# A change to a kernel

A Trainium2 kernel in raw Bass. Each change is traced through the code before it is run; then its result is given, and at the end why.

## The inputs

From the reference program:

~~~python
D_MODEL = 1024
BATCH = 1
SEQ = 512
DEPTH = 1
ATTN_GROUPS = ((128, 1), (512, 4), (2048, 16))
N_ATTN_GROUPS = len(ATTN_GROUPS)
ATTN_HEADS_PER_GROUP = 4
ATTN_HEAD_DIM = 128
ATTN_WIDTH = N_ATTN_GROUPS * ATTN_HEADS_PER_GROUP * ATTN_HEAD_DIM
ATTN_OUT_WIDTH = ATTN_HEADS_PER_GROUP * ATTN_HEAD_DIM
ROPE_THETA = 500000.0
ROPE_DIM = ATTN_HEAD_DIM // 4
MLSTM_HEADS = 4
MLSTM_WIDTH = D_MODEL
MLSTM_HEAD_DIM = MLSTM_WIDTH // MLSTM_HEADS
MLSTM_CHUNK = 64
CONV_WIDTH = 4
N_EXPERTS = 32
TOP_K = 4
D_FF = D_MODEL
SWIGLU_LIMIT = 7.0
SWIGLU_ALPHA = 1.702
MOE_BLOCK = 128
RMS_EPS = 1e-5
LN_EPS = 1e-5
IN_SPLIT_SIZES = (ATTN_WIDTH, ATTN_WIDTH, ATTN_WIDTH,
                  MLSTM_WIDTH, MLSTM_WIDTH, MLSTM_WIDTH,
                  MLSTM_WIDTH,
                  MLSTM_HEADS, MLSTM_HEADS,
                  D_MODEL, D_MODEL)
D_IN = sum(IN_SPLIT_SIZES)
kernel_name = 'hybrid_dilated_attn_mlstm_moe_block'
_drawn_inputs = setup_inputs
def setup_inputs(seed: int = 0) -> dict:
    key = jax.random.key(seed)
    ks = jax.random.split(key, 20)
    f32 = jnp.float32
    nrm = lambda k, shp: jax.random.normal(k, shp, f32)
    H = MLSTM_HEADS
    b_i = 0.1 * nrm(ks[5], (DEPTH, H))
    b_f = jnp.linspace(3.0, 6.0, H, dtype=f32)[None, :] + 0.1 * nrm(ks[6], (DEPTH, H))
    return {
        'x': nrm(ks[0], (BATCH, SEQ, D_MODEL)),
        'positions': (jnp.arange(SEQ, dtype=jnp.int32)[None, :]
                      + jax.random.randint(ks[1], (BATCH, 1), 0, 4096, dtype=jnp.int32)),
        'g_mix': 1.0 + 0.05 * nrm(ks[2], (DEPTH, D_MODEL)),
        'w_in': nrm(ks[3], (DEPTH, D_MODEL, D_IN)) * D_MODEL ** -0.5,
        'conv_qk': nrm(ks[4], (DEPTH, CONV_WIDTH, 2 * MLSTM_WIDTH)) * CONV_WIDTH ** -0.5,
        'b_if': jnp.concatenate([b_i, b_f], axis=-1),
        'g_mlstm_norm': 1.0 + 0.05 * nrm(ks[7], (DEPTH, MLSTM_WIDTH)),
        'w_attn_out': nrm(ks[8], (DEPTH, ATTN_OUT_WIDTH, D_MODEL)) * ATTN_OUT_WIDTH ** -0.5,
        'w_mlstm_out': nrm(ks[9], (DEPTH, MLSTM_WIDTH, D_MODEL)) * MLSTM_WIDTH ** -0.5,
        'w_mix_out': nrm(ks[10], (DEPTH, D_MODEL, D_MODEL)) * D_MODEL ** -0.5,
        'g_ffn': 1.0 + 0.05 * nrm(ks[11], (DEPTH, D_MODEL)),
        'w_router': nrm(ks[12], (DEPTH, D_MODEL, N_EXPERTS)) * D_MODEL ** -0.5,
        'b_router': 0.01 * nrm(ks[13], (DEPTH, N_EXPERTS)),
        'w_gate_up': nrm(ks[14], (DEPTH, N_EXPERTS, D_MODEL, 2 * D_FF)) * D_MODEL ** -0.5,
        'b_gate_up': 0.02 * nrm(ks[15], (DEPTH, N_EXPERTS, 2 * D_FF)),
        'w_down': nrm(ks[16], (DEPTH, N_EXPERTS, D_FF, D_MODEL)) * D_FF ** -0.5,
        'b_down': 0.02 * nrm(ks[17], (DEPTH, N_EXPERTS, D_MODEL)),
        'g_final': 1.0 + 0.05 * nrm(ks[18], (D_MODEL,)),
    }
def setup_inputs(seed=0):
    import zlib
    import numpy as np
    out = dict(_drawn_inputs(seed))
    spreads = {}
    factors = {'b_gate_up': 5.289, 'b_down': 6.091}
    for name, (base, spread) in spreads.items():
        noise = np.random.default_rng([zlib.crc32(name.encode()), seed]).standard_normal(out[name].shape)
        drawn = base * np.exp(spread * noise) if base else spread * noise
        out[name] = __import__('jax').numpy.asarray(drawn.astype(out[name].dtype))
    for name, factor in factors.items():
        out[name] = (out[name] * factor).astype(out[name].dtype)
    return out
~~~

## The kernel

This version passes the check below. Parts that the changes do not touch are left out, as marked.

~~~python
from contextlib import ExitStack
import numpy as np
# ... lines 3 to 8 stand in the diff
ALU = mybir.AluOpType
ACT = mybir.ActivationFunctionType
AX = mybir.AxisListType
P = 128
BANK = 512
NEG = -1.0e30
# ... lines 15 to 22 left out
DMA = 16
# ... lines 24 to 26 left out
        self.eng, self.sem, self.total, self.base, self.n = eng, sem, 0, 0, 0
    def begin(self, turn, per_turn):
        self.total += self.n
        self.per, self.base, self.n = per_turn, self.total + turn * per_turn, 0
# ... lines 31 to 33 left out
        self.base, self.n = self.total, 0
    def mark(self, ins):
        self.n += 1
        ins.then_inc(self.sem, 1)
    def settle(self):
        self.eng.wait_ge(self.sem, self.base + self.n)
    def step(self, ins):
        self.mark(ins)
        self.settle()
class Region:
    def __init__(self, nc, start, end):
        self.nc, self.at, self.end = nc, start, end
    def tensor(self, name, shape, dt=F32):
        size = 1
        for n in shape[1:]:
            size *= n
        size = -(-size * (2 if dt == BF16 else 4) // 32) * 32
        assert self.at + size <= self.end, f"{name}: {self.at + size} of {self.end}"
        t = self.nc.alloc_sbuf_tensor_at(name, shape, dt, offset=self.at)
        self.at += size
        return t
def hybrid_block(nc, x, positions, g_mix, w_in, conv_qk, b_if, g_mlstm_norm, w_attn_out, w_mlstm_out, w_mix_out,
                 g_ffn, w_router, b_router, w_gate_up, b_gate_up, w_down, b_down, g_final, out):
    _, T, D = x.shape
    NT = T // P
    KD = D // P
    E = w_router.shape[2]
    F = w_down.shape[2]
    F2 = 2 * F
    H = 4
    G = 3
    DH = 128
    MDH = D // H
    QK_SCALE = float(DH) ** -0.5
    MK_SCALE = float(MDH) ** -0.5
    TAPS = conv_qk.shape[1]
    CT = 2 * D // P
    ROT = DH // 4
# ... lines 72 to 80 left out
    def chunked(w):
        return w.rearrange("(k p) n -> p k n", p=P)
    w_in_v, wa_v, wm_v, wmix_v = chunked(w_in[0]), chunked(w_attn_out[0]), chunked(w_mlstm_out[0]), chunked(w_mix_out[0])
    gu_v = w_gate_up[0].rearrange("e (k p) n -> p e k n", p=P)
    dn_v = w_down[0].rearrange("e (k p) n -> p e k n", p=P)
    x_v = x[0].rearrange("(i p) d -> p i d", p=P)
    out_v = out[0].rearrange("(i p) d -> p i d", p=P)
    xn_rows = nc.dram_tensor("xn_rows", (T, D), F32).ap()
    y_rows = nc.dram_tensor("y_rows", (T * TOP_K, D), F32).ap()
# ... lines 90 to 110 stand in the diff
    attT = mixed.tensor("attT", [P, H, T])
    memT = mixed.tensor("memT", [P, KD, T])
    mem = Region(nc, mixed.at, mixed.end)
    raw = mem.tensor("raw", [P, 4, T + TAPS - 1])
# ... lines 115 to 117 left out
    VN = MDH + 2
    vN = mem.tensor("vN", [P, NT, VN])
    wexp = mem.tensor("wexp", [P, NT, T])
    AT = mem.tensor("AT", [P, NT, T])
# ... lines 122 to 125 left out
    cmask = mem.tensor("cmask", [P, P])
# ... lines 127 to 137 left out
    pre.tensor("skip_to_wexp", [P, 4 * (T + TAPS - 1) + 8 * T + 2 * T + NT * VN])
    wif = pre.tensor("wif", [P, KD, 64])
    gat = pre.tensor("gat", [64, 3, T])
    ce = pre.tensor("ce", [64, T])
# ... lines 142 to 150 stand in the diff
    vh = att.tensor("vh", [P, G, NT, P])
    SC = T + 2 * P
    sm = att.tensor("sm", [P, 2, SC])
    pr = att.tensor("pr", [P, 2, SC])
# ... lines 155 to 166 stand in the diff
    rcos = masks.tensor("rcos", [ROT, T])
    rsin = masks.tensor("rsin", [ROT, T])
    start = Region(nc, pre.at, mixed.end)
    vrow = start.tensor("vrow", [88, P])
    frow = start.tensor("frow", [1, 2, P])
# ... lines 172 to 177 stand in the diff
    ex = Region(nc, keep.at + RING, nc.sbuf_usable_end)
    xg = ex.tensor("xg", [P, D])
# ... lines 180 to 216 left out
    with ctx:
        ps = ctx.enter_context(nc.psum_tensor("ps", [P, 8, BANK], F32))
        def sem(name):
            return ctx.enter_context(nc.semaphore(name))
# ... lines 221 to 227 stand in the diff
            sem(n) for n in ("x_square", "x_var", "x_std", "xw_ready", "xw_used", "xnT_ready"))
        vecT_done, angle_ready, sines_ready, m4_ready = (
            sem(n) for n in ("vecT_done", "angle_ready", "sines_ready", "m4_ready"))
        m4_made, sines_done, num_out = sem("m4_made"), sem("sines_done"), sem("num_out")
        gate_mm, gate_abs, gate_ln, gate_rows, gate_T, gate_cols, nmb_mm, nmb_ready = (
            sem(n) for n in ("gate_mm", "gate_abs", "gate_ln", "gate_rows", "gate_T", "gate_cols", "nmb_mm", "nmb_ready"))
        w_used, proj_out = sem("w_used"), sem("proj_out")
        conv_ready, qk_ready, cols_ready, wexp_ready, mv_T, vN_ready, at_mm, at_ready, num_mm, hvar_ready, hstd_ready, hn_ready, hn_T, mem_ready = (
            sem(n) for n in ("conv_ready", "qk_ready", "cols_ready", "wexp_ready", "mv_T", "vN_ready", "at_mm", "at_ready",
                             "num_mm", "hvar_ready", "hstd_ready", "hn_ready", "hn_T", "mem_ready"))
# ... lines 238 to 240 left out
        sg_ready, merged, mix_mm, h_ready = (sem(n) for n in ("sg_ready", "merged", "mix_mm", "h_ready"))
        h_square, h_var, h_std, hw_ready, hw_used, xn2T_ready, lg_mm, top_ready, gk_ready, memb_ready, pos_mm, tbl_ready = (
            sem(n) for n in ("h_square", "h_var", "h_std", "hw_ready", "hw_used", "xn2T_ready", "lg_mm",
                             "top_ready", "gk_ready", "memb_ready", "pos_mm", "tbl_ready"))
        late_tables, bias_ready, flag_ready, slot_ready = (sem(n) for n in ("late_tables", "bias_ready", "flag_ready", "slot_ready"))
        gu_in = [sem(f"gu_in{s}") for s in range(KD)]
        dn_in = [sem(f"dn_in{s}") for s in range(KD // 2)]
        gu_used, dn_used, te_ready, sel_ready, meta_mm, meta_ready, gathered, xg_T, xT_ready, up_read, gt_ready, sg_ready2, act_ready, act_T, actT_ready, gcur_ready, y_ready, y_stored = (
            sem(n) for n in ("gu_used", "dn_used", "te_ready", "sel_ready", "meta_mm", "meta_ready", "gathered", "xg_T", "xT_ready",
                             "up_read", "gt_ready", "sg_ready2", "act_ready", "act_T", "actT_ready", "gcur_ready", "y_ready", "y_stored"))
        all_stored, gfin_in, f_sum, f_square, f_var, f_std, o_ready, o_stored = (
            sem(n) for n in ("all_stored", "gfin_in", "f_sum", "f_square", "f_var", "f_std", "o_ready", "o_stored"))
# ... lines 253 to 259 stand in the diff
        MRG0 = ATT0 + N_ATT * H
        MIX0 = MRG0 + N_MRG * (KD // 2)
        def mem_cols(h):
# ... lines 263 to 268 stand in the diff
        gfin = dnw[:, 0, :]
# ... lines 270 to 276 left out
        def _(sp):
# ... lines 278 to 281 left out
            for i in range(NT):
                nc.sync.dma_start(hres[:, i, :], x_v[:, i, :]).then_inc(x_in[i], DMA)
            nc.sync.dma_start(bcol[0:H, :], b_if[:, 0:H].rearrange("a h -> h a")).then_inc(bif_in, DMA)
            nc.sync.dma_start(bcol[32:32 + H, :], b_if[:, H:2 * H].rearrange("a h -> h a")).then_inc(bif_in, DMA)
# ... lines 286 to 330 stand in the diff
            def load_gu(e, s):
                nc.sync.dma_start(guw[:, s, :], gu_v[:, bass.ds(e, 1), s, :].rearrange("p a n -> p (a n)")).then_inc(gu_in[s], DMA)
            def load_dn(e, s):
                nc.sync.dma_start(dnw[:, 2 * s:2 * s + 2, :],
                                  dn_v[:, bass.ds(e, 1), 2 * s:2 * s + 2, :].rearrange("p a k n -> p (a k) n")).then_inc(dn_in[s], DMA)
# ... lines 336 to 346 stand in the diff
                load_gu(1, s)
            with sp.Fori(2, E) as e:
                before = sp.snap(e - 1)
                for s in range(KD):
                    sp.wait_ge(gu_used, KD * (e - 1) + s + 1)
# ... lines 352 to 378 left out
        def _(pool):
            own = Chain(pool, pool_step)
            g = nc.gpsimd
            def table(name, ins):
                ins.then_inc(tables, 1)
                pool.wait_ge(tables, made[name])
# ... lines 385 to 396 left out
            table("rows", g.affine_select(out=head_sel[:], in_=head_sel[:], compare_op=ALU.not_equal, fill=1.0, base=0,
                                  pattern=[[-1, H], [0, P]], channel_multiplier=1))
            table("raw", g.memset(raw[:, :, 0:TAPS - 1], 0.0))
# ... lines 400 to 415 stand in the diff
                                     pattern=[[1, NT], [-1, T]], channel_multiplier=NT))
            own.step(g.affine_select(out=m0, in_=m0, compare_op=ALU.is_ge, fill=NEG, base=WINDOW0,
                                     pattern=[[-1, NT], [1, T]], channel_multiplier=-NT))
            own.step(g.affine_select(out=m1, in_=m1, compare_op=ALU.is_ge, fill=NEG, base=0,
                                     pattern=[[0, NT], [-1, P]], channel_multiplier=1))
# ... lines 421 to 430 stand in the diff
                                         pattern=[[-1, E], [0, P]], channel_multiplier=1))
# ... lines 432 to 440 stand in the diff
            own.step(g.iota(tokf[:, 0, :], pattern=[[P, NT]], base=-ABSENT, channel_multiplier=1,
                            allow_small_or_imprecise_dtypes=True))
            own.step(g.iota(tokf[:, 1, :], pattern=[[TOP_K * P, NT]], base=-ABSENT, channel_multiplier=TOP_K,
                            allow_small_or_imprecise_dtypes=True))
# ... lines 445 to 503 left out
        def _(pe):
            mm, tr = nc.tensor.matmul, nc.tensor.transpose
            pe.wait_ge(tables, made["ident"])
            pe.wait_ge(vec_in, 4 * DMA)
            tr(ps[:, 7, 0:88], vrow[:, :], ident[0:88, 0:88]).then_inc(vecT_done, 1)
# ... lines 509 to 515 stand in the diff
                        pe.wait_ge(done, 2 * (i - 2) + b + 1)
                    for k in range(4):
# ... lines 518 to 539 stand in the diff
                for i in range(NT):
                    last = tr(ps[:, 5, i * 64:(i + 1) * 64], ce[:, i * P:(i + 1) * P], ident[0:64, 0:64])
                last.then_inc(gate_T, 1)
# ... lines 543 to 587 left out
            def att_head(h):
                for j in range(N_ATT):
# ... lines 590 to 596 stand in the diff
                        src = avraw[:, g, i * P:(i + 1) * P] if g == 0 else avraw[:, g, i:T:NT]
                        last = tr(ps[:, (6, 7, 5)[g], i * P:(i + 1) * P], src, ident[:])
                    last.then_inc(av_T, 1)
# ... lines 600 to 611 left out
                for r in range(NT):
# ... lines 613 to 626 left out
                    for m in range(6):
                        v = vh[:, 0, m, :] if m < NT else vh[:, m - NT + 1, r, :]
                        last = mm(ps[:, r % 2, 0:P], v, pT[:, m, :], start=(m == 0), stop=(m == 5))
                    last.then_inc(pv_mm, 1)
            if STOP >= 3:
                att_head(0)
                with pe.Fori(1, H) as h:
# ... lines 634 to 645 stand in the diff
            pe.wait_ge(mem_ready, 2 * H)
            merge_step(0)
            with pe.Fori(1, KD // 2) as b:
                merge_step(b)
            pe.wait_ge(merged, KD)
            for i in range(NT):
                for n in range(2):
                    if i >= 2:
# ... lines 654 to 674 stand in the diff
            for i in range(NT):
                for j in range(i):
                    mm(ps[:, 5, i * E:(i + 1) * E], onesb[:], memb[:, j, :], start=(j == 0), stop=False)
                mm(ps[:, 5, i * E:(i + 1) * E], tri[:], memb[:, i, :], start=(i == 0), stop=True)
            for j in range(NT):
                last = mm(ps[:, 5, NT * E:(NT + 1) * E], onesb[:], memb[:, j, :], start=(j == 0), stop=(j == NT - 1))
# ... lines 681 to 757 left out
        def _(sc):
# ... lines 759 to 763 left out
            def std(n, ready, done):
                sc.wait_ge(ready, 1)
                a(ssq[:, n, :], ssq[:, n, :], ACT.Sqrt).then_inc(done, 1)
            for i in range(NT):
                if i:
# ... lines 769 to 786 stand in the diff
                    sc.wait_ge(sines_done, 1)
                    for n in range(H):
                        sc.wait_ge(nmb_mm, n + 1)
                        nc.scalar.copy(nmb[:, n, :], ps[:, 6 + n % 2, :]).then_inc(nmb_ready, 1)
                for u in range(2):
# ... lines 792 to 797 stand in the diff
                for u in range(2):
# ... lines 799 to 804 stand in the diff
                    a(wexp[:, j, j * P:(j + 1) * P], nmd[:, j * P:(j + 1) * P], ACT.Exp, bias=ch[:, j:j + 1]).then_inc(wexp_ready, 1)
# ... lines 806 to 815 left out
            with sc.Fori(1, H) as h:
                mem_head(h)
            def att_head(h):
# ... lines 819 to 827 stand in the diff
                def weights(r):
# ... lines 829 to 832 left out
                for r in range(NT):
# ... lines 834 to 836 left out
                    nc.scalar.copy(pT[:, 0:4, :].rearrange("p m c -> p (m c)"), ps[:, 6, :]).then_inc(pT_act, 1)
            if STOP >= 3:
                att_head(0)
                with sc.Fori(1, H) as h:
# ... lines 841 to 856 stand in the diff
                if i:
# ... lines 858 to 905 left out
        def _(dve):
# ... lines 907 to 912 left out
            def scaled_chunks(count, gain, ready, at):
                for b in range(2):
                    dve.wait_ge(count[0], count[1] + b + 1)
                    bank, dst = at(b)
                    tt(dst, ps[:, bank, :].rearrange("p (k c) -> p k c", k=4),
                       vecT[:, gain + 4 * b:gain + 4 * b + 4].unsqueeze(2).to_broadcast([P, 4, P]), ALU.mult).then_inc(ready, 1)
            dve.wait_ge(vecT_done, 2)
            own.mark(v.tensor_copy(vecT[:], ps[:, 7, 0:88]))
            own.mark(v.tensor_copy(fcol[:], ps[:, 6, 0:2]))
            own.settle()
# ... lines 923 to 937 stand in the diff
            C3 = TWO_PI - C1 - C2
# ... lines 939 to 1038 left out
            def att_head(h):
# ... lines 1040 to 1063 left out
                for r in range(NT):
# ... lines 1065 to 1071 left out
                    v.tensor_copy(attT[:, bass.ds(h, 1), r:T:NT].rearrange("p a t -> p (a t)"), ps[:, r % 2, 0:P]).then_inc(att_ready, 1)
            if STOP >= 3:
                dve.wait_ge(tables, made["amask"])
# ... lines 1075 to 1080 stand in the diff
                    own.end(H - 1)
            if STOP < 4:
                return
            def merge_step(b):
                for u in range(2):
                    for j in range(2):
                        dve.wait_ge(w_used, MRG0 + N_MRG * b + 4 * u + 2 + j + 1)
                        dve.wait_ge(sg_ready, 4 * b + 2 * u + j + 1)
                        own.mark(tt(mgt[:, u, j, :], ps[:, 4 * u + 2 + j, :], sgm[:, u, j, :], ALU.mult))
# ... lines 1090 to 1095 stand in the diff
            with dve.Fori(1, KD // 2) as b:
                own.begin(b - 1, 4)
                merge_step(b)
                own.end(KD // 2 - 1)
# ... lines 1100 to 1105 stand in the diff
                return
            variance(1, h_square, h_var)
            dve.wait_ge(h_std, 1)
            own.step(v.reciprocal(rstd[:, 1, :], ssq[:, 1, :]))
            for i in range(NT):
# ... lines 1111 to 1122 stand in the diff
                own.step(v.max(v8[:, i, :], lg[:, i, :]))
                own.mark(v.max_index(i8[:, i, :], v8[:, i, :], lg[:, i, :]))
            own.settle()
            own.mark(v.tensor_copy(i8f[:], i8[:]))
            tt(gk[:], v8[:, :, 0:TOP_K], v8[:, :, 0:1].to_broadcast([P, NT, TOP_K]), ALU.subtract).then_inc(top_ready, 1)
# ... lines 1128 to 1235 left out
    shape = arrays["in_x"].shape
# ... lines 1237 to 1240 left out
~~~

## The check

Each version is built for the chip and then run in the instruction-level simulator with its race detector on. The run must end, and the outputs must be finite and agree with the reference within bounds. A version can fail by a data race, a semaphore race, a deadlock, NaN or inf, wrong values, a read of memory that it has not written, or a refusal by the build. The simulator fills memory that was never written with NaN and refuses most reads of bytes that still belong to an earlier tile.

## Change 1, to the kernel above

~~~diff
--- before.py
+++ after.py
@@ -3,6 +3,7 @@
 import concourse.bass as bass
 from concourse import mybir
 F32 = mybir.dt.float32
+F32R = mybir.dt.float32r
 BF16 = mybir.dt.bfloat16
 I32 = mybir.dt.int32
 U32 = mybir.dt.uint32
@@ -90,21 +91,26 @@
     xn_v = xn_rows.rearrange("(i p) d -> p i d", p=P)
     y_v = y_rows.rearrange("(i p k) d -> p i (k d)", p=P, k=TOP_K)
     keep = Region(nc, -(-nc.sbuf_base // 64) * 64, nc.sbuf_usable_end)
+    late_split = Region(nc, keep.at, keep.at + 4 * D * 4)
     hres = keep.tensor("hres", [P, NT, D])
-    xnT = keep.tensor("xnT", [P, KD, T])
-    xw = keep.tensor("xw", [P, 2, D])
+    router_xT = Region(nc, keep.at, keep.at + KD * T * 4)
+    xh = keep.tensor("xh", [P, KD, T], F32R)
+    router = Region(nc, keep.at, keep.at + KD * T * 4)
+    xl = keep.tensor("xl", [P, KD, T], F32R)
     sel = keep.tensor("sel", [P, E, P], BF16)
     bsp = keep.tensor("bsp", [P, F2 + D], BF16)
     ident = keep.tensor("ident", [P, P])
     vecT = keep.tensor("vecT", [P, 88])
-    lg = keep.tensor("lg", [P, NT, E])
-    brt = keep.tensor("brt", [P, E])
-    wr = keep.tensor("wr", [P, KD, E])
-    iota_slot = keep.tensor("iota_slot", [P, P])
     ssq = keep.tensor("ssq", [P, 3, NT])
     rstd = keep.tensor("rstd", [P, 3, NT])
     flag = keep.tensor("flag", [P, 1], I32)
     tick = keep.tensor("tick", [P, 1])
+    xn2T = router_xT.tensor("xn2T", [P, KD, T])
+    xw2 = router.tensor("xw2", [P, 2, D])
+    lg = router.tensor("lg", [P, NT, E])
+    brt = router.tensor("brt", [P, E])
+    wr = router.tensor("wr", [P, KD, E])
+    iota_slot = router.tensor("iota_slot", [P, P])
     GMIX, GFFN, GMEM = TAPS * CT, TAPS * CT + KD, TAPS * CT + 2 * KD
     RING = 12 * F2 * 4
     mixed = Region(nc, keep.at, keep.at + RING)
@@ -142,9 +148,10 @@
     ones_row = pre.tensor("ones_row", [H, T])
     head_sel = pre.tensor("head_sel", [H, H, P])
     bcol = pre.tensor("bcol", [64, 1])
-    brow_at = Region(nc, mixed.at, mixed.end)
-    brow_at.tensor("skip_to_qkf", [P, 4 * (T + TAPS - 1) + 4 * T])
-    brow = brow_at.tensor("brow", [P, F2 + D])
+    norm = Region(nc, mixed.at, mixed.end)
+    norm.tensor("skip_to_qkf", [P, 4 * (T + TAPS - 1) + 4 * T])
+    xw = norm.tensor("xw", [P, 2, D])
+    xt = norm.tensor("xt", [P, 2, 4 * P])
     att = Region(nc, mixed.at, mixed.end)
     qk = att.tensor("qk", [P, 2 * G, T])
     avraw = att.tensor("avraw", [P, G, T])
@@ -155,12 +162,22 @@
     pT = att.tensor("pT", [P, 6, P])
     rs = att.tensor("rs", [ROT, 2 * G, T])
     smax = att.tensor("smax", [P, 2, 4])
+    brow = att.tensor("brow", [P, F2 + D])
     mrg = Region(nc, mixed.at, mixed.end)
+    attR = mrg.tensor("attR", [P, H, T], F32R)
+    attL = mrg.tensor("attL", [P, H, T], F32R)
+    memR = mrg.tensor("memR", [P, KD, T], F32R)
+    memL = mrg.tensor("memL", [P, KD, T], F32R)
     sgm = mrg.tensor("sgm", [P, 2, 2, T])
     mgt = mrg.tensor("mgt", [P, 2, 2, T])
+    wmix1 = mrg.tensor("wmix1", [P, 2, D])
+    mixw = Region(nc, keep.at, mixed.at)
+    wmix0 = mixw.tensor("wmix0", [P, KD - 2, D])
     tail = Region(nc, keep.at + RING, nc.sbuf_usable_end)
     mergedT = tail.tensor("mergedT", [P, KD, T])
-    wring = tail.tensor("wring", [P, 9, D])
+    wraw = tail.tensor("wraw", [P, 4, D])
+    split0 = tail.tensor("split0", [P, 2, 2, D], F32R)
+    split1 = late_split.tensor("split1", [P, 2, 2, D], F32R)
     fcol = tail.tensor("fcol", [P, 2])
     masks = Region(nc, keep.at + RING, tail.end)
     amask = masks.tensor("amask", [P, NT, SC])
@@ -172,6 +189,8 @@
     post = start.tensor("post", [ROT, T], I32)
     ang = start.tensor("ang", [ROT, 3, T])
     m4 = start.tensor("m4", [P, P], I32)
+    wifh = start.tensor("wifh", [P, KD, 64], F32R)
+    wifl = start.tensor("wifl", [P, KD, 64], F32R)
     exp_ring = Region(nc, keep.at, keep.at + RING)
     guw = exp_ring.tensor("guw", [P, KD, F2])
     dnw = exp_ring.tensor("dnw", [P, KD, D])
@@ -221,7 +240,10 @@
         x_in = [sem(f"x_in{i}") for i in range(NT)]
         vec_in, pos_in, bif_in, wif_in, brow_in, router_in = (
             sem(n) for n in ("vec_in", "pos_in", "bif_in", "wif_in", "brow_in", "router_in"))
-        w_in_slot = [sem(f"w_in_slot{s}") for s in range(9)]
+        w_in_slot = [sem(f"w_in_slot{s}") for s in range(4)]
+        wmix_in = [sem(f"wmix_in{k}") for k in range(KD)]
+        rounded, w_split, xt_ready, xh_ready, wif_round, wif_split, am_round, am_split = (
+            sem(n) for n in ("rounded", "w_split", "xt_ready", "xh_ready", "wif_round", "wif_split", "am_round", "am_split"))
         pool_step, dve_step, act_step = sem("pool_step"), sem("dve_step"), sem("act_step")
         tables = sem("tables")
         x_square, x_var, x_std, xw_ready, xw_used, xnT_ready = (
@@ -253,7 +275,7 @@
         pool_over, dve_over, act_over = sem("pool_over"), sem("dve_over"), sem("act_over")
         y_in = [sem(f"y_in{i}") for i in range(NT)]
         xn_stored = [sem(f"xn_stored{i}") for i in range(NT)]
-        TABLES = ("ident", "wif", "ce", "rows", "raw", "vN", "amask", "cmask", "slots", "sel")
+        TABLES = ("ident", "wif", "ce", "rows", "raw", "vN", "cmask", "amask", "sel")
         made = {name: n + 1 for n, name in enumerate(TABLES)}
         N_MEM, N_ATT, N_MRG = 8, 3 * G, 8
         ATT0 = N_MEM * H
@@ -263,6 +285,8 @@
             return [c + MDH * h + P * u for c in (MQ, MK, MV, MO) for u in range(2)]
         def att_cols(h):
             return [c + H * DH * g + DH * h for c in (AQ, AK, AV) for g in range(G)]
+        def split(slot):
+            return (split0, split1)[slot // 2][:, slot % 2]
         def col(expr):
             return bass.ds(expr, P)
         yfin = guw[:].rearrange("p (i a) n -> p i (a n)", i=NT)
@@ -286,45 +310,52 @@
             sp.wait_ge(tables, made["wif"])
             nc.sync.dma_start(wif[:, :, 0:H], w_in_v[:, :, MI:MI + H]).then_inc(wif_in, DMA)
             nc.sync.dma_start(wif[:, :, 32:32 + H], w_in_v[:, :, MF:MF + H]).then_inc(wif_in, DMA)
+            def load_tile(slot, c, w=w_in_v):
+                nk = w.shape[1]
+                nc.sync.dma_start(wraw[:, slot, 0:nk * P].rearrange("p (k n) -> p k n", n=P), w[:, :, col(c)]).then_inc(w_in_slot[slot], DMA)
             for j, c in enumerate(mem_cols(0)):
-                nc.sync.dma_start(wring[:, j, :].rearrange("p (k n) -> p k n", n=P), w_in_v[:, :, c:c + P]).then_inc(w_in_slot[j], DMA)
+                if j >= 4:
+                    sp.wait_ge(w_split, j - 3)
+                load_tile(j % 4, c)
                 if j == 0:
                     nc.sync.dma_start(post[:], positions[0:1, :].to_broadcast([ROT, T])).then_inc(pos_in, DMA)
-                    for g in (0, 64, 96):
-                        nc.sync.dma_start(brow[g:g + E, 0:F2], b_gate_up[0]).then_inc(brow_in, DMA)
-                        nc.sync.dma_start(brow[g:g + E, F2:F2 + D], b_down[0]).then_inc(brow_in, DMA)
             with sp.Fori(1, H) as h:
                 for j, c in enumerate([sp.snap(c) for c in mem_cols(h)]):
-                    sp.wait_ge(w_used, N_MEM * (h - 1) + j + 1)
-                    nc.sync.dma_start(wring[:, j, :].rearrange("p (k n) -> p k n", n=P), w_in_v[:, :, col(c)]).then_inc(w_in_slot[j], DMA)
-            nc.sync.dma_start(brt[:], b_router[0:1, :].to_broadcast([P, E])).then_inc(router_in, DMA)
-            nc.sync.dma_start(wr[:], chunked(w_router[0])).then_inc(router_in, DMA)
+                    sp.wait_ge(w_split, N_MEM * h + j - 3)
+                    load_tile(j % 4, c)
             for j, c in enumerate(att_cols(0)):
-                if j < N_MEM:
-                    sp.wait_ge(w_used, N_MEM * (H - 1) + j + 1)
-                nc.sync.dma_start(wring[:, j, :].rearrange("p (k n) -> p k n", n=P), w_in_v[:, :, c:c + P]).then_inc(w_in_slot[j], DMA)
+                sp.wait_ge(w_split, ATT0 + j - (3 if j < 3 else 2))
+                load_tile(j % 3, c)
+            sp.wait_ge(mem_ready, 2 * H)
+            for g in (0, 64, 96):
+                nc.sync.dma_start(brow[g:g + E, 0:F2], b_gate_up[0]).then_inc(brow_in, DMA)
+                nc.sync.dma_start(brow[g:g + E, F2:F2 + D], b_down[0]).then_inc(brow_in, DMA)
             with sp.Fori(1, H) as h:
                 for j, c in enumerate([sp.snap(c) for c in att_cols(h)]):
-                    sp.wait_ge(w_used, ATT0 + N_ATT * (h - 1) + j + 1)
-                    nc.sync.dma_start(wring[:, j, :].rearrange("p (k n) -> p k n", n=P), w_in_v[:, :, col(c)]).then_inc(w_in_slot[j], DMA)
-            def merge_tiles(b, before):
+                    sp.wait_ge(w_split, ATT0 + N_ATT * h + j - 2)
+                    load_tile(j % 3, c)
+            def merge_tiles(b, first=False):
                 at = [P * (2 * b + u) + k0 for u in range(2) for k0 in (GA, GM, 0, 0)]
-                if not isinstance(b, int):
+                if not first:
                     at = [sp.snap(a) for a in at]
                 for u in range(2):
                     for j, w in enumerate((w_in_v, w_in_v, wa_v, wm_v)):
-                        s = 4 * u + j
-                        if j != 2:
-                            sp.wait_ge(w_used, before + s + 1 + (j == 1))
-                        nk = w.shape[1]
-                        nc.sync.dma_start(wring[:, s, 0:nk * P].rearrange("p (k n) -> p k n", n=P),
-                                          w[:, :, col(at[s])]).then_inc(w_in_slot[s], DMA)
-            merge_tiles(0, ATT0 + N_ATT * (H - 1))
+                        if j == 0:
+                            sp.wait_ge(w_split, MRG0 + N_MRG * b + 4 * u - (2 if first and u == 0 else 3))
+                        if j == 1:
+                            sp.wait_ge(w_split, MRG0 + N_MRG * b + 4 * u)
+                        load_tile(j, at[4 * u + j], w)
+            merge_tiles(0, first=True)
+            sp.wait_ge(am_split, 3)
+            for k in range(KD):
+                nc.sync.dma_start(wmix0[:, k, :] if k < KD - 2 else wmix1[:, k - KD + 2, :], wmix_v[:, k, :]).then_inc(wmix_in[k], DMA)
             with sp.Fori(1, KD // 2) as b:
-                merge_tiles(b, MRG0 + N_MRG * (b - 1))
-            for k in range(KD):
-                sp.wait_ge(w_used, MRG0 + N_MRG * (KD // 2 - 1) + k + 1)
-                nc.sync.dma_start(wring[:, k, :], wmix_v[:, k, :]).then_inc(w_in_slot[k], DMA)
+                merge_tiles(b)
+            sp.wait_ge(w_used, MIX0)
+            for i in range(NT):
+                nc.sync.dma_start(hres[:, i, :], x_v[:, i, :]).then_inc(x_in[i], DMA)
+            nc.sync.dma_start(brt[:], b_router[0:1, :].to_broadcast([P, E])).then_inc(router_in, DMA)
+            nc.sync.dma_start(wr[:], chunked(w_router[0])).then_inc(router_in, DMA)
             if STOP < 5:
                 return
             sp.wait_ge(merged, KD)
@@ -336,11 +367,15 @@
             def store_normed():
                 for i in range(NT):
                     sp.wait_ge(hw_ready, i + 1)
-                    nc.sync.dma_start(xn_v[:, i, :], xw[:, i % 2, :]).then_inc(xn_stored[i], DMA)
-            for s in range(KD):
+                    nc.sync.dma_start(xn_v[:, i, :], xw2[:, i % 2, :]).then_inc(xn_stored[i], DMA)
+            for s in range(3, KD):
                 load_gu(0, s)
-            for s in range(KD // 2):
+            for s in range(KD // 2 - 1):
                 load_dn(0, s)
+            sp.wait_ge(mix_mm, 2 * NT)
+            for s in range(3):
+                load_gu(0, s)
+            load_dn(0, KD // 2 - 1)
             store_normed()
             for s in range(KD):
                 sp.wait_ge(gu_used, s + 1)
@@ -400,16 +435,15 @@
             table("vN", g.memset(vN[:, :, MDH:VN], 1.0))
             g.iota(m4[:], pattern=[[-1, P]], base=P, channel_multiplier=1).then_inc(m4_made, 1)
             pool.wait_ge(m4_made, 1)
-            own.step(g.memset(bsp[32:64], 0.0))
-            pool.wait_ge(brow_in, 6 * DMA)
-            hi, lo = slice(64, P), slice(96, P)
-            own.step(g.tensor_copy(bsp[0:E], brow[0:E]))
-            own.step(g.tensor_copy(bsp[hi], brow[hi]))
-            own.step(g.tensor_tensor(brow[hi], brow[hi], bsp[hi], ALU.subtract))
-            own.step(g.tensor_copy(bsp[hi], brow[hi]))
-            own.step(g.tensor_tensor(brow[lo], brow[lo], bsp[lo], ALU.subtract))
-            g.tensor_copy(bsp[lo], brow[lo]).then_inc(bias_ready, 1)
-            pool.wait_ge(bias_ready, 1)
+            own.step(g.memset(cmask[:], 0.0))
+            table("cmask", g.affine_select(out=cmask[:], in_=cmask[:], compare_op=ALU.is_ge, fill=NEG, base=0,
+                                  pattern=[[1, P]], channel_multiplier=-1))
+            def rest(n, slot, nk=KD):
+                pool.wait_ge(rounded, n + 1)
+                g.tensor_tensor(split(slot)[:, 1, 0:nk * P], wraw[:, slot, 0:nk * P], split(slot)[:, 0, 0:nk * P], ALU.subtract).then_inc(w_split, 1)
+            for j in range(N_MEM):
+                rest(j, j % 4)
+            pool.wait_ge(w_split, N_MEM)
             own.step(g.memset(amask[:, :, 0:T + P], 0.0))
             m0, m1, m2 = amask[:, :, 0:T], amask[:, :, T:T + P], amask[:, :, T + P:SC]
             own.step(g.affine_select(out=m0, in_=m0, compare_op=ALU.is_ge, fill=NEG, base=0,
@@ -421,10 +455,13 @@
             pool.wait_ge(m4_ready, 1)
             table("amask", g.affine_select(out=m2, in_=m2, compare_op=ALU.is_ge, fill=NEG, base=0,
                                   pattern=[[0, NT], [-1, P]], channel_multiplier=1))
-            own.step(g.memset(cmask[:], 0.0))
-            table("cmask", g.affine_select(out=cmask[:], in_=cmask[:], compare_op=ALU.is_ge, fill=NEG, base=0,
-                                  pattern=[[1, P]], channel_multiplier=-1))
-            table("slots", g.iota(iota_slot[:], pattern=[[1, P]], base=0, channel_multiplier=0, allow_small_or_imprecise_dtypes=True))
+            with pool.Fori(1, H) as h:
+                for j in range(N_MEM):
+                    rest(N_MEM * h + j, j % 4)
+            for j in range(N_ATT):
+                rest(ATT0 + j, j % 3)
+            pool.wait_ge(w_split, ATT0 + N_ATT)
+            own.step(g.memset(bsp[32:64], 0.0))
             own.step(g.memset(sel[:], 0.0))
             for q in (0, 64):
                 own.step(g.affine_select(out=sel[q:q + E], in_=sel[q:q + E], compare_op=ALU.not_equal, fill=1.0, base=0,
@@ -432,9 +469,17 @@
             table("sel", g.affine_select(out=sel[96:P], in_=sel[96:P], compare_op=ALU.not_equal, fill=1.0, base=0,
                                   pattern=[[-1, E], [0, P]], channel_multiplier=1))
             own.settle()
+            with pool.Fori(1, H) as h:
+                for j in range(N_ATT):
+                    rest(ATT0 + N_ATT * h + j, j % 3)
+            with pool.Fori(0, KD // 2) as b:
+                for u in range(2):
+                    for j in range(4):
+                        rest(MRG0 + N_MRG * b + 4 * u + j, j, H if j == 2 else KD)
             if STOP < 5:
                 return
             pool.wait_ge(mix_mm, 2 * NT)
+            own.step(g.iota(iota_slot[:], pattern=[[1, P]], base=0, channel_multiplier=0, allow_small_or_imprecise_dtypes=True))
             own.step(g.memset(xg[:], 0.0))
             own.step(g.iota(iota_e[:], pattern=[[1, E]], base=0, channel_multiplier=0, allow_small_or_imprecise_dtypes=True))
             own.step(g.iota(iota_k[:], pattern=[[1, TOP_K]], base=0, channel_multiplier=0, allow_small_or_imprecise_dtypes=True))
@@ -509,7 +554,7 @@
             pe.wait_ge(tables, made["rows"])
             tr(ps[:, 6, 0:1], frow[0:1, 0, :], ident[0:1, 0:1])
             tr(ps[:, 6, 1:2], frow[0:1, 1, :], ident[0:1, 0:1]).then_inc(vecT_done, 1)
-            def transpose_rows(ready, used, done, i):
+            def transpose_rows(xw, ready, used, done, i):
                 pe.wait_ge(ready, i + 1)
                 for b in range(2):
                     if i >= 2:
@@ -518,22 +563,25 @@
                         last = tr(ps[:, 2 * (i % 2) + b, k * P:(k + 1) * P], xw[:, i % 2, (4 * b + k) * P:(4 * b + k + 1) * P], ident[:])
                     last.then_inc(used, 1)
             for i in range(NT):
-                transpose_rows(xw_ready, xw_used, xnT_ready, i)
-            pe.wait_ge(wif_in, 2 * DMA)
+                transpose_rows(xw, xw_ready, xw_used, xnT_ready, i)
+            def product(out, wh, wl, rh, rl, nk):
+                for k in range(nk):
+                    mm(out, wh(k), rh[:, k, :], start=(k == 0), stop=False)
+                    mm(out, wh(k), rl[:, k, :], start=False, stop=False)
+                    last = mm(out, wl(k), rh[:, k, :], start=False, stop=(k == nk - 1))
+                return last
+            pe.wait_ge(wif_split, 1)
             pe.wait_ge(xnT_ready, 2 * NT)
-            for k in range(KD):
-                last = mm(ps[0:64, 4, :], wif[:, k, :], xnT[:, k, :], start=(k == 0), stop=(k == KD - 1))
-            last.then_inc(gate_mm, 1)
-            def project(slot, uses, bank, rhs=xnT, nk=KD):
-                pe.wait_ge(w_in_slot[slot], DMA * uses)
-                for k in range(nk):
-                    last = mm(ps[:, bank, :], wring[:, slot, k * P:(k + 1) * P], rhs[:, k, :], start=(k == 0), stop=(k == nk - 1))
-                last.then_inc(w_used, 1)
+            product(ps[0:64, 4, :], lambda k: wifh[:, k, :], lambda k: wifl[:, k, :], xh, xl, KD).then_inc(gate_mm, 1)
+            def project(n, slot, bank, rh=xh, rl=xl, nk=KD):
+                pe.wait_ge(w_split, n + 1)
+                product(ps[:, bank, :], lambda k: split(slot)[:, 0, k * P:(k + 1) * P], lambda k: split(slot)[:, 1, k * P:(k + 1) * P],
+                        rh, rl, nk).then_inc(w_used, 1)
             def mem_tile(h, j):
                 n = N_MEM * h + j
                 if not isinstance(h, int) or n >= 2:
                     pe.wait_ge(proj_out, n - 1)
-                project(j, h + 1, j % 2)
+                project(n, j % 4, j % 2)
             def mem_gates():
                 pe.wait_ge(tables, made["ce"])
                 pe.wait_ge(gate_rows, 2)
@@ -590,7 +638,7 @@
                     pe.wait_ge(proj_out, ATT0 + N_ATT * h + j - (1 if j else 0))
                     if j < 2:
                         pe.wait_ge(att_ready, NT * h)
-                    project(j, h + 1 + (H if j < N_MEM else 0), j % 2)
+                    project(ATT0 + N_ATT * h + j, j % 3, j % 2)
                 for g in range(G):
                     pe.wait_ge(proj_out, ATT0 + N_ATT * h + 2 * G + g + 1)
                     for i in range(NT):
@@ -634,12 +682,13 @@
                     att_head(h)
             def merge_step(b):
                 for u in range(2):
-                    for j, (rhs, nk) in enumerate(((xnT, KD), (xnT, KD), (attT, H), (memT, KD))):
+                    for j, (rh, rl, nk) in enumerate(((xh, xl, KD), (xh, xl, KD), (attR, attL, H), (memR, memL, KD))):
                         if j < 2:
                             pe.wait_ge(sg_ready, 4 * b)
                         else:
                             pe.wait_ge(merged, 2 * b)
-                        project(4 * u + j, 2 * H + b + 1, 4 * u + j, rhs, nk)
+                            pe.wait_ge(am_split, 1 if j == 2 else 3)
+                        project(MRG0 + N_MRG * b + 4 * u + j, j, 4 * u + j, rh, rl, nk)
             if STOP < 4:
                 return
             pe.wait_ge(att_ready, NT * H)
@@ -654,21 +703,21 @@
                         pe.wait_ge(h_ready, 2 * (i - 2) + n + 1)
                     for k in range(KD):
                         if i == 0 and n == 0:
-                            pe.wait_ge(w_in_slot[k], DMA * (2 * H + KD // 2 + 1))
-                        last = mm(ps[:, 4 + 2 * (i % 2) + n, :], mergedT[:, k, i * P:(i + 1) * P], wring[:, k, n * BANK:(n + 1) * BANK],
+                            pe.wait_ge(wmix_in[k], DMA)
+                        last = mm(ps[:, 4 + 2 * (i % 2) + n, :], mergedT[:, k, i * P:(i + 1) * P], (wmix0[:, k, n * BANK:(n + 1) * BANK] if k < KD - 2 else wmix1[:, k - KD + 2, n * BANK:(n + 1) * BANK]),
                                   start=(k == 0), stop=(k == KD - 1))
                     last.then_inc(mix_mm, 1)
             if STOP < 5:
                 return
             for i in range(NT):
-                transpose_rows(hw_ready, hw_used, xn2T_ready, i)
+                transpose_rows(xw2, hw_ready, hw_used, xn2T_ready, i)
             pe.wait_ge(router_in, 2 * DMA)
             for i in range(NT):
                 pe.wait_ge(xn2T_ready, 2 * (i + 1))
                 if i == 0:
                     pe.wait_ge(h_ready, 2 * NT)
                 for k in range(KD):
-                    last = mm(ps[:, 4, i * E:(i + 1) * E], xnT[:, k, i * P:(i + 1) * P], wr[:, k, :], start=(k == 0), stop=(k == KD - 1))
+                    last = mm(ps[:, 4, i * E:(i + 1) * E], xn2T[:, k, i * P:(i + 1) * P], wr[:, k, :], start=(k == 0), stop=(k == KD - 1))
                 last.then_inc(lg_mm, 1)
             pe.wait_ge(late_tables, 1)
             pe.wait_ge(memb_ready, 1)
@@ -769,18 +818,51 @@
                     sc.wait_ge(x_square, i)
                 squares(i, x_in[i], DMA, 0, x_square)
             std(0, x_var, x_std)
+            sc.wait_ge(wif_in, 2 * DMA)
+            nc.scalar.copy(wifh[:], wif[:]).then_inc(wif_round, 1)
+            for n in range(2 * NT):
+                sc.wait_ge(xt_ready, n + 1)
+                nc.scalar.copy(xh[:, 4 * (n % 2):4 * (n % 2) + 4, (n // 2) * P:(n // 2 + 1) * P],
+                               xt[:, n % 2, :].rearrange("p (k c) -> p k c", k=4)).then_inc(xh_ready, 1)
+            def round_tile(slot, uses):
+                sc.wait_ge(w_in_slot[slot], DMA * uses)
+                nc.scalar.copy(split(slot)[:, 0, :], wraw[:, slot, :]).then_inc(rounded, 1)
+            def next_of_mem(h, j):
+                j = j + 3
+                if j < N_MEM:
+                    round_tile(j % 4, 2 * h + j // 4 + 1)
+                else:
+                    round_tile(j - N_MEM, 2 * h + 3)
+            def next_of_att(h, j):
+                j = j + 3
+                if j < N_ATT:
+                    round_tile(j % 3, 2 * H + 3 * h + j // 3 + 1)
+                else:
+                    round_tile(j - N_ATT, 2 * H + 3 * h + 4)
+            def next_of_merge(b, t, last):
+                t = t + 3
+                if t >= N_MRG and last:
+                    return
+                if t >= N_MRG:
+                    b, t = b + 1, t - N_MRG
+                s = t % 4
+                round_tile(s, (2 * H if s == 3 else 5 * H) + 2 * b + t // 4 + 1)
+            round_tile(0, 1)
+            round_tile(1, 1)
+            sc.wait_ge(xw_ready, NT)
+            round_tile(2, 1)
             sc.wait_ge(angle_ready, 2)
             a(rcos[:], ang[:, 1, :], ACT.Sin).then_inc(sines_ready, 1)
             a(rsin[:], ang[:, 2, :], ACT.Sin).then_inc(sines_ready, 1)
             sc.wait_ge(gate_abs, 1)
             own.step(a(gat[0:H, 2, :], gat[0:H, 2, :], ACT.Exp))
             a(gat[0:H, 2, :], gat[0:H, 2, :], ACT.Ln, bias=1.0).then_inc(gate_ln, 1)
-            sc.wait_ge(bias_ready, 1)
             def mem_head(h, first=False):
                 sc.wait_ge(conv_ready, 4 * h)
                 for j in range(4):
                     sc.wait_ge(w_used, N_MEM * h + j + 1)
                     nc.scalar.copy(raw[:, j, TAPS - 1:], ps[:, j % 2, :]).then_inc(proj_out, 1)
+                    next_of_mem(h, j)
                 if first:
                     sc.wait_ge(gate_cols, 1)
                     a(expE[:], ceT[:, :, 32:32 + H], ACT.Exp).then_inc(gate_cols, 1)
@@ -792,6 +874,7 @@
                     sc.wait_ge(w_used, N_MEM * h + 4 + u + 1)
                     sc.wait_ge(mv_T, 2 * h)
                     nc.scalar.copy(mvraw[:, u, :], ps[:, u, :]).then_inc(proj_out, 1)
+                    next_of_mem(h, 4 + u)
                 sc.wait_ge(conv_ready, 4 * (h + 1))
                 sc.wait_ge(at_mm, NT * h)
                 a(qkf[:], cv[:], ACT.Silu).then_inc(qk_ready, 1)
@@ -799,6 +882,7 @@
                     sc.wait_ge(w_used, N_MEM * h + 6 + u + 1)
                     sc.wait_ge(mem_ready, 2 * h)
                     a(sgo[:, u, :], ps[:, u, :], ACT.Sigmoid).then_inc(proj_out, 1)
+                    next_of_mem(h, 6 + u)
                 sc.wait_ge(cols_ready, 3 * (h + 1))
                 sc.wait_ge(at_ready, NT * h)
                 for j in range(NT):
@@ -819,9 +903,11 @@
                 for j in range(2 * G):
                     sc.wait_ge(w_used, ATT0 + N_ATT * h + j + 1)
                     nc.scalar.copy(qk[:, j, :], ps[:, j % 2, :]).then_inc(proj_out, 1)
+                    next_of_att(h, j)
                 for g in range(G):
                     sc.wait_ge(w_used, ATT0 + N_ATT * h + 2 * G + g + 1)
                     nc.scalar.copy(avraw[:, g, :], ps[:, g % 2, :]).then_inc(proj_out, 1)
+                    next_of_att(h, 2 * G + g)
                 for g in range(G):
                     sc.wait_ge(av_T, G * h + g + 1)
                     nc.scalar.copy(vh[:, g, :, :].rearrange("p i c -> p (i c)"), ps[:, (6, 7, 5)[g], :]).then_inc(vh_ready, 1)
@@ -841,16 +927,24 @@
                     att_head(h)
             if STOP < 4:
                 return
-            def merge_step(b):
+            def merge_step(b, last=False):
                 for u in range(2):
                     for j in range(2):
                         sc.wait_ge(w_used, MRG0 + N_MRG * b + 4 * u + j + 1)
                         sc.wait_ge(merged, 2 * b)
                         a(sgm[:, u, j, :], ps[:, 4 * u + j, :], ACT.Sigmoid).then_inc(sg_ready, 1)
+                        next_of_merge(b, 4 * u + j, last)
+                    for j in range(2, 4):
+                        sc.wait_ge(w_used, MRG0 + N_MRG * b + 4 * u + j)
+                        next_of_merge(b, 4 * u + j, last)
             sc.wait_ge(att_ready, NT * H)
+            nc.scalar.copy(attR[:], attT[:]).then_inc(am_round, 1)
+            for c in range(2):
+                nc.scalar.copy(memR[:, 4 * c:4 * c + 4, :], memT[:, 4 * c:4 * c + 4, :]).then_inc(am_round, 1)
             merge_step(0)
-            with sc.Fori(1, KD // 2) as b:
+            with sc.Fori(1, KD // 2 - 1) as b:
                 merge_step(b)
+            merge_step(KD // 2 - 1, last=True)
             if STOP < 5:
                 return
             for i in range(NT):
@@ -923,15 +1017,30 @@
             variance(0, x_square, x_var)
             dve.wait_ge(x_std, 1)
             own.step(v.reciprocal(rstd[:, 0, :], ssq[:, 0, :]))
-            for i in range(NT):
+            four = lambda t: t.rearrange("p (k c) -> p k c", k=4)
+            def x_rest(n):
+                dve.wait_ge(xh_ready, n + 1)
+                at = (slice(None), slice(4 * (n % 2), 4 * (n % 2) + 4), slice((n // 2) * P, (n // 2 + 1) * P))
+                tt(xl[at], four(xt[:, n % 2, :]), xh[at], ALU.subtract).then_inc(xnT_ready, 1)
+            for i in range(NT + 1):
                 if i >= 2:
                     dve.wait_ge(xw_used, 2 * (i - 1))
-                ts(xw[:, i % 2, :], hres[:, i, :], rstd[:, 0, i:i + 1], None, ALU.mult).then_inc(xw_ready, 1)
-                if i:
-                    scaled_chunks((xw_used, 2 * (i - 1)), GMIX, xnT_ready,
-                                  lambda b, i=i - 1: (2 * (i % 2) + b, xnT[:, 4 * b:4 * b + 4, i * P:(i + 1) * P]))
-            scaled_chunks((xw_used, 2 * (NT - 1)), GMIX, xnT_ready,
-                          lambda b, i=NT - 1: (2 * (i % 2) + b, xnT[:, 4 * b:4 * b + 4, i * P:(i + 1) * P]))
+                if i < NT:
+                    ts(xw[:, i % 2, :], hres[:, i, :], rstd[:, 0, i:i + 1], None, ALU.mult).then_inc(xw_ready, 1)
+                if i == 0:
+                    continue
+                for n in (2 * i - 2, 2 * i - 1):
+                    dve.wait_ge(xw_used, n + 1)
+                    if n >= 2:
+                        dve.wait_ge(xnT_ready, n - 1)
+                    tt(four(xt[:, n % 2, :]), ps[:, n % 4, :].rearrange("p (k c) -> p k c", k=4),
+                       vecT[:, GMIX + 4 * (n % 2):GMIX + 4 * (n % 2) + 4].unsqueeze(2).to_broadcast([P, 4, P]), ALU.mult).then_inc(xt_ready, 1)
+                    if n == 0:
+                        dve.wait_ge(wif_round, 1)
+                        tt(wifl[:], wif[:], wifh[:], ALU.subtract).then_inc(wif_split, 1)
+                    else:
+                        x_rest(n - 1)
+            x_rest(2 * NT - 1)
             TWO_PI = 2.0 * float(np.pi)
             C1 = 6.28125
             C2 = float(np.float32(np.round((TWO_PI - C1) * 2 ** 21) / 2 ** 21))
@@ -1075,6 +1184,15 @@
                 own.begin(0, 11)
                 att_head(0)
                 own.end(1)
+                dve.wait_ge(tables, made["sel"])
+                dve.wait_ge(brow_in, 6 * DMA)
+                hi, lo = slice(64, P), slice(96, P)
+                own.mark(v.tensor_copy(bsp[0:E], brow[0:E]))
+                own.step(v.tensor_copy(bsp[hi], brow[hi]))
+                own.step(tt(brow[hi], brow[hi], bsp[hi], ALU.subtract))
+                own.step(v.tensor_copy(bsp[hi], brow[hi]))
+                own.step(tt(brow[lo], brow[lo], bsp[lo], ALU.subtract))
+                v.tensor_copy(bsp[lo], brow[lo]).then_inc(bias_ready, 1)
                 with dve.Fori(1, H) as h:
                     own.begin(h - 1, 11)
                     att_head(h)
@@ -1090,6 +1208,12 @@
                     own.settle()
                     tt(mergedT[:, bass.ds(2 * b + u, 1), :].rearrange("p a t -> p (a t)"), mgt[:, u, 0, :], mgt[:, u, 1, :],
                        ALU.add).then_inc(merged, 1)
+            dve.wait_ge(am_round, 1)
+            tt(attL[:], attT[:], attR[:], ALU.subtract).then_inc(am_split, 1)
+            for c in range(2):
+                dve.wait_ge(am_round, c + 2)
+                at = (slice(None), slice(4 * c, 4 * c + 4))
+                tt(memL[at], memT[at], memR[at], ALU.subtract).then_inc(am_split, 1)
             own.begin(0, 4)
             merge_step(0)
             own.end(1)
@@ -1100,6 +1224,7 @@
             for i in range(NT):
                 for n in range(2):
                     dve.wait_ge(mix_mm, 2 * i + n + 1)
+                    dve.wait_ge(x_in[i], 2 * DMA)
                     hn = hres[:, i, n * BANK:(n + 1) * BANK]
                     tt(hn, hn, ps[:, 4 + 2 * (i % 2) + n, :], ALU.add).then_inc(h_ready, 1)
             if STOP < 5:
@@ -1111,12 +1236,12 @@
                 if i >= 2:
                     dve.wait_ge(hw_used, 2 * (i - 1))
                     dve.wait_ge(xn_stored[i - 2], DMA)
-                ts(xw[:, i % 2, :], hres[:, i, :], rstd[:, 1, i:i + 1], None, ALU.mult).then_inc(hw_ready, 1)
+                ts(xw2[:, i % 2, :], hres[:, i, :], rstd[:, 1, i:i + 1], None, ALU.mult).then_inc(hw_ready, 1)
                 if i:
                     scaled_chunks((hw_used, 2 * (i - 1)), GFFN, xn2T_ready,
-                                  lambda b, i=i - 1: (2 * (i % 2) + b, xnT[:, 4 * b:4 * b + 4, i * P:(i + 1) * P]))
+                                  lambda b, i=i - 1: (2 * (i % 2) + b, xn2T[:, 4 * b:4 * b + 4, i * P:(i + 1) * P]))
             scaled_chunks((hw_used, 2 * (NT - 1)), GFFN, xn2T_ready,
-                          lambda b, i=NT - 1: (2 * (i % 2) + b, xnT[:, 4 * b:4 * b + 4, i * P:(i + 1) * P]))
+                          lambda b, i=NT - 1: (2 * (i % 2) + b, xn2T[:, 4 * b:4 * b + 4, i * P:(i + 1) * P]))
             dve.wait_ge(lg_mm, NT)
             own.step(tt(lg[:], ps[:, 4, 0:NT * E].rearrange("p (i e) -> p i e", i=NT), brt[:].unsqueeze(1).to_broadcast([P, NT, E]), ALU.add))
             for i in range(NT):
~~~

### Trace

1. Hunks in order.
 - Names and keep: F32R; `xnT`, `xw` become `xh`, `xl`; `late_split` lies on `hres`, `router_xT` on `xh`, `router` on `xl`.
 - Overlays: `xw`, `xt` over qkf onward; `brow` ends `att`; `mrg` gains attR/attL/memR/memL and `wmix1`; `wmix0` lies on attT+memT; `wring` becomes `wraw`, `split0`, `split1`; `wifh`, `wifl` join `start`.
 - Semaphores: four `w_in_slot`, `wmix_in`, and eight for rounding. TABLES drops "slots" and puts cmask before amask.
 - SP: four- and three-slot loads, later `brow`, a second `hres` load, reordered expert loads.
 - Pool: `rest` per tile, amask later, `iota_slot` after mix.
 - PE: three-term `product`. ScalarE: `round_tile`. VectorE: `x_rest`, bias split, attL/memL.

2. Space. Keep is 3*16384 + 8192 + 6144 + 512 + 352 + 64 + 64 + 32 + 32 = 64544. RING is 12*2048*4 = 98304. Tail is 3*16384 + 32 = 49184. The sum is 212032, plus the rounded base. The Trainium skill's SBUF page leaves about 208 KiB, 212992 bytes, after descriptor scratch. The margin is 960 bytes less the base; `sbuf_base` and the contents of `ex` are not printed, so a small risk remains.

3. Sub-regions. `mrg` starts at 24576: 8192+8192+16384+16384+8192+8192+8192 = 73728, ending exactly at 98304. `att` sums to 64544 of 73728. `start` ends at relative 61568. `router` uses 10368 of 16384. amask+rcos+rsin = 16384 cover only mergedT, so wraw and split0 are clear of them.

4. Does `xw`/`xt` meet a live buffer? skip_to_qkf rounds to 16448, as raw 8256 + cv 8192. `xw` is 16448..24640, `xt` 24640..28736, and vN begins at 28736. The old `sc.wait_ge(bias_ready, 1)` guarded `brow` here. Later writes to these bytes follow PE's `pe.wait_ge(xnT_ready, 2 * NT)` and then `w_used`, which cover every read.

5. Normalisation pipeline. Chunk n uses bank n%4, matching 2*(i%2)+b. At n=2 the wait is xnT_ready>=1, given by `x_rest(0)`, issued at n=1. At n=3 it is 2, from `x_rest(1)` issued at n=2. At n=7 it is 6, from `x_rest(5)` issued at n=6. Row 2 on PE needs counts 1 and 2, already issued; row 3 needs 3 and 4, issued at n=3 and n=4. VectorE waits `wif_round` after xt chunk 0, and ScalarE does that copy before its xh loop, needing only wif_in. No cycle forms.

6. Does `split1` destroy `hres` while it is read? Slots 0 and 1 are split0. Slot 2 is rounded after `sc.wait_ge(xw_ready, NT)`, the last scaled read; the squares are earlier on ScalarE and feed that chain. Slot 3 follows. The reload follows `sp.wait_ge(w_used, MIX0)`, when PE has finished every split, and VectorE waits `x_in[i], 2 * DMA`.

7. mLSTM tiles. Tile 4 loads at w_split>=1, so tile 0 has been read by both engines. In head 1, j=0 waits 5, so tile 4 is done. Rounding tile n+3 follows w_used>=n+1, so tile n-1, the slot's former owner, is used. Slot uses are 2h+j//4+1; the last head's overflow gives 2*3+3 = 9 = 2H+1, the first attention use.

8. Attention tiles. Tiles 0, 1, 2 wait w_split 29, 30, 31, freeing mLSTM tiles 28, 29, 30. Tile 3 waits 33, freeing tile 0. Head 3, j=8 waits 32+27+6 = 65, so tile 64 wait-counted as count 65 covers global tile 32+27+5 = 64 in the same slot. Uses reach 2H+12 = 20; merge starts at 5H+1 = 21. These agree.

9. Merge tiles. Tile 0 waits MRG0-2, freeing global MRG0-3 in slot 0. Tile 1 waits MRG0, covering slots 1..3. Tile 3 is rounded after tile 0's sigmoid, with use 2H+1 = 9 for slot 3. Tile 5 is rounded at w_used>=MRG0+2, so tile 1 is consumed; its load needs w_split MRG0+4, which tile 3 already supplies. At b=3 the `last` return stops at t+3>=8. The wo tile rounds 1024 columns although 512 were loaded; the upper half holds an earlier full tile, so it was written.

10. Could Pool's later tables block a loop? amask follows eight splits and m4_ready; m4 lies in `start`, prepared before memory heads, though that VectorE line is unprinted. "sel" follows ATT0+9 splits; tile 8 is rounded after tile 5's output, without VectorE's bias work. VectorE then waits "sel" and brow_in; SP sends `brow` after mem_ready>=8, already reached when attention runs. The queues make progress.

11. Bias chain counts. After `own.end(1)` one mark and four steps give five increments; `begin` adds n=5 to total before the eleven-step turns. Each in-place subtract is settled. `bsp[32:64]` is zeroed before "sel". Both inputs start in the same quadrant, 64 or 96.

12. attT/memT reuse. `attR` follows att_ready 16; L parts follow am_round 1, 2, 3. wmix loads follow am_split>=3, after both readers. PE tile 2 waits 1, tile 3 waits 3.

13. Does an expert load land on a weight still in use? wmix0 is 0..24576, guw rows 0..2. wmix1 is 90112..98304, dnw pair 3. Exactly those loads follow `sp.wait_ge(mix_mm, 2 * NT)`; the rest land on operands finished at merged 8.

14. Late overlays. wr and brt land on `xl` after w_used MIX0; iota_slot and xn2T follow mix_mm. The consumer's wait on iota_slot is unprinted; `late_tables` exists for it.

15. Moved cmask. It is now written before m4_ready is waited for; its offset depends on lines left out, so an overlap with `start` cannot be formed.

16. Operands. F32R feeds both matmul sides, each produced by a rounding copy or an F32R-output subtract. Pool touches only SBUF. hi*hi + hi*lo + lo*hi drops only the product of two residuals. The Trainium skill does not state F32R's operand rules beyond LDWEIGHTS and DMA remarks.

17. Weighing. No printed line yields a fault. The riskiest new access is `split1` over `hres`, closed by `sc.wait_ge(xw_ready, NT)` and `sp.wait_ge(w_used, MIX0)`. Residual risks are the sub-kilobyte space margin and cmask's unseen offset. The version is expected to pass.

Verdict before the run: it passes the check (chance of passing: 77 in 100).

### Result

The version passed the check.

## Why change 1 passed

A near version failed with a data race:

~~~text
RaceCondition: Single-core race (core 0)
WRITE(dnw_133) without proper synchronization with prior op READ(wmix1_115) which is PE instruction #2802, but this WRITE is only synchronized with PE instructions through #2795. The current op is SDMA packets on HWDGE queue of SP (qSPDynamicHW) engines 0,1,2,3,4,5,6,7,8,9,10,11,12,13,14,15 (#141 on engine 0).
Prior Instruction I-3063 :  PE Matmult wait:S[wmix_in6]>=16 out=[dt.float32@ps_set+2048:[[4096, 128], [1, 512]]] in=[dt.float32@wmix1_115_set:[[2048, 128], [1, 512]], dt.float32@mergedT_117_set+3072:[[4096, 128], [1, 128]]] start_tensor_calc=False stop_tensor_calc=False tile_size=(128, 128) tile_position=(0, 0) 
[cut]
~~~

From that version to this one:

~~~diff
--- before.py
+++ after.py
@@ -371,9 +371,10 @@
             for s in range(3, KD):
                 load_gu(0, s)
-            for s in range(KD // 2):
+            for s in range(KD // 2 - 1):
                 load_dn(0, s)
             sp.wait_ge(mix_mm, 2 * NT)
             for s in range(3):
                 load_gu(0, s)
+            load_dn(0, KD // 2 - 1)
             store_normed()
             for s in range(KD):
~~~

The place where the near version broke is the `wmix1` overlay. From `keep.at`, `dnw` starts at 8*8192 = 65536, so its rows 6 and 7 occupy 90112..98304. `wmix1` ends `mrg` on exactly those bytes: 24576 + 65536 = 90112.

The line that protects it is `sp.wait_ge(mix_mm, 2 * NT)`, now standing before `load_dn(0, KD // 2 - 1)`. `mix_mm` reaches 8 only when all eight output blocks have read `wmix1`.

In the near version the loop was `for s in range(KD // 2)`, ahead of that wait, so pair 3 was ordered only by `merged` reaching KD. The message shows the result: a WRITE of `dnw` against a PE matmul reading `wmix1`. That matmul waits on `wmix_in6` and reads `mergedT` at 3072 = 6*512, so it is k = 6 of the first block, PE #2802. The write was synchronized through #2795, seven instructions earlier, consistent with the last PE instruction before k = 0.

Pairs 0 to 2 (65536..90112) cover only part of `memL`, `sgm` and `mgt`, finished at `merged` 8, so they may stay early. The deciding rule is in the code and the message: overlaid bytes that another engine reads need a semaphore wait covering the last reader. The Trainium skill's architecture page adds that engines synchronize only through semaphores.

On a chip. No chip run of this version is shown, and a pass in the simulator leaves that open.

The trace in hindsight. The forecast was right. Step 13 holds the decisive check: it placed `wmix1` on `dnw` pair 3 and named the `mix_mm` wait. Step 17 instead ranked `split1` over `hres` as riskiest; the near run shows the `wmix1` edge was the one that had broken.

No step on space or ordering is false. The aside that closes step 16 is inexact: the remarks on float32r in the source it names also concern the column groups of matmuls; the forecast did not rest on it. The recounts agree: keep 64544, `att` 64544, `start` 61568, `mrg` 73728, and slot uses 9, 20 and 21.

The pass settles the 960-byte space doubt of step 2 and, for the checker, the operand doubt of step 16. Steps 10, 14 and 15 rested on left-out lines: VectorE's `m4` writes, the wait before `iota_slot` is read, and the offset of `cmask`. The pass shows that none of these fails in the simulator.

To carry over. When weights are overlaid on a ring that a later phase refills, map each refill to its byte range and check that its wait covers the last reader of those bytes, not merely of the previous stage.
